# A change to a kernel

A Trainium2 kernel in Tile. Each change is traced through the code before it is run; then its result is given, and at the end why.

## The inputs

From the reference program:

~~~python
D_MODEL = 1024
BATCH = 1
SEQ = 256
DEPTH = 2
CHUNK = 64
Q_BLOCK = 128
NORM_EPS = 1e-6
MLA_HEADS = 8
MLA_Q_LORA = 512
MLA_KV_LORA = 256
MLA_NOPE = 128
MLA_ROPE = 64
MLA_V = 128
MLA_WIDTH = MLA_HEADS * MLA_V
ROPE_BASE = 10000.0
RWKV_HEAD = 64
RWKV_HEADS = D_MODEL // RWKV_HEAD
RWKV_WIDTH = RWKV_HEADS * RWKV_HEAD
RWKV_DECAY_LORA = 64
RWKV_AAA_LORA = 64
RWKV_SHIFT_COLS = 3 * RWKV_WIDTH + RWKV_DECAY_LORA + RWKV_AAA_LORA
RWKV_GN_EPS = 64e-5
GLA_HEADS = 4
GLA_KEY_WIDTH = D_MODEL // 2
GLA_WIDTH = D_MODEL
GLA_DK = GLA_KEY_WIDTH // GLA_HEADS
GLA_DV = GLA_WIDTH // GLA_HEADS
GLA_GATE_LORA = 16
GLA_GATE_NORM = 16.0
IN_SIZES = (
    MLA_Q_LORA, MLA_KV_LORA, MLA_ROPE, MLA_WIDTH,
    RWKV_SHIFT_COLS, RWKV_WIDTH,
    GLA_KEY_WIDTH, GLA_KEY_WIDTH, GLA_WIDTH, GLA_GATE_LORA, GLA_WIDTH,
    D_MODEL, D_MODEL, D_MODEL,
)
N_IN = sum(IN_SIZES)
kernel_name = "hybrid_mla_rwkv7_gla_stream_block"
_first_inputs = setup_inputs
~~~

The reference program's inputs, by name, type and shape:

~~~text
x: float32 [1, 256, 1024]
c: float32 [1, 1024]
positions: int32 [1, 256]
ada_w: float32 [2, 1024, 3072]
ada_b: float32 [2, 3072]
norm_pre: float32 [2, 1024]
norm_post: float32 [2, 1024]
w_in: float32 [2, 1024, 12240]
rwkv_mu: float32 [2, 3200]
mla_q_norm: float32 [2, 512]
mla_kv_norm: float32 [2, 256]
mla_w_uq: float32 [2, 512, 1536]
mla_w_ukv: float32 [2, 256, 2048]
mla_w_o: float32 [2, 1024, 1024]
rwkv_w0: float32 [2, 1024]
rwkv_w2: float32 [2, 64, 1024]
rwkv_a0: float32 [2, 1024]
rwkv_a2: float32 [2, 64, 1024]
rwkv_k_k: float32 [2, 1024]
rwkv_k_a: float32 [2, 1024]
rwkv_r_k: float32 [2, 16, 64]
rwkv_ln_w: float32 [2, 1024]
rwkv_ln_b: float32 [2, 1024]
rwkv_w_o: float32 [2, 1024, 1024]
gla_w2: float32 [2, 16, 512]
gla_b: float32 [2, 512]
gla_norm: float32 [2, 256]
gla_w_o: float32 [2, 1024, 1024]
w_out: float32 [2, 1024, 1024]
~~~

## The kernel

This version passes the check below. Parts that the changes do not touch are left out, as marked.

~~~python
import math
from contextlib import ExitStack
import numpy as np
import concourse.bass as bass
import concourse.tile as tile
from concourse import mybir
from concourse._compat import with_exitstack
F32 = mybir.dt.float32
BF16 = mybir.dt.bfloat16
F32R = mybir.dt.float32r
I32 = mybir.dt.int32
AF = mybir.ActivationFunctionType
ALU = mybir.AluOpType
AX = mybir.AxisListType
PSUM = bass.MemoryType.PSUM
DRAM = bass.MemoryType.DRAM
P = 128
T = 256
D = 1024
KD = 8
# ... lines 21 to 25 left out
GLA_SCALE = 128 ** -0.5
# ... lines 27 to 33 left out
S_GQ, S_GK, S_GV, S_GZ, S_GATE_C = 7, 9, 11, 15, 19
S_CQ, S_CKV, S_MZ, S_GATE_A, S_RZ, S_GATE_B = 29, 31, 32, 36, 40, 44
# ... lines 36 to 42 left out
CHUNK = 1024
# ... lines 44 to 55 left out
        hi = Fraction(round(f * 4096), 4096)
# ... lines 57 to 77 left out
):
    nc = tc.nc
    V, A, G, PE = nc.vector, nc.scalar, nc.gpsimd, nc.tensor
# ... lines 81 to 86 stand in the diff
    ps_m = ctx.enter_context(tc.tile_pool(name="ps_m", bufs=3, space=PSUM))
    xsrc = [x.rearrange("(i p) d -> i p d", p=P), dram.tile([2, P, D], F32, tag="x1", name="x1", bufs=1)]
# ... lines 89 to 103 left out
    ident = cut(P)
    gmask = cut(128)
    amask = cut(P)
    halfsel = cut(2)
    sgn = cut(1)
    one_b = cut(1)
    ifreq = cut(1)
    eps6 = cut(1)
    gneps = cut(1)
# ... lines 113 to 115 left out
    def sums(ps, src, sel):
        for half in range(2):
            PE.matmul(ps[:, half], src[:, half * P:(half + 1) * P], sel, start=True, stop=True)
    def to_rows(pool, src, n, nm):
        hl = pool.tile([P, 2, 2, n], F32R, tag=f"hl{n}", name=f"hl{nm}", bufs=2)
        V.tensor_copy(hl[:, :, 0], src)
        V.tensor_sub(hl[:, :, 1], src, hl[:, :, 0].bitcast(F32))
        ps = ps_m.tile([2 * n, T], F32, tag="m", name=f"ptr{nm}")
        for half in range(2):
            PE.matmul(
                ps[:, half * P:(half + 1) * P], hl[:, half].rearrange("p a b -> p (a b)").bitcast(F32), ident,
                start=True, stop=True)
        rows = pool.tile([2 * n, T], F32R, tag=f"rows{n}", name=f"rows{nm}", bufs=2)
        A.copy(rows, ps)
        return rows
    def spread(ps, rows, j, sel):
# ... lines 132 to 137 stand in the diff
        with tc.tile_pool(name="rope", bufs=1, reuse_waits="tile") as rp:
            posi = rp.tile([P, T], I32, name="posi")
# ... lines 140 to 179 left out
        L = Layer()
        L.par = const.tile([P, NPAR], F32, tag="par", name=f"par{l}", bufs=2)
        nc.sync.dma_start(L.par, par[l])
        L.mod = const.tile([P, 24], F32, tag="mod", name=f"mod{l}", bufs=2)
        L.der = const.tile([P, 25 + 8 + 8 + 8], F32, tag="der", name=f"der{l}", bufs=2)
        L.s1 = const.tile([P, 8], F32, tag="s1", name=f"s1_{l}", bufs=2)
        L.gcol = const.tile([P, 8], F32, tag="gcol", name=f"gcol{l}", bufs=2)
        L.p = lambda n, i=0, w=1: L.par[:, POFF[n] + i:POFF[n] + i + w]
        return L
    def derive(L):
        mu0 = POFF["mu_l"]
        G.tensor_scalar(L.der[:, 0:25], L.par[:, mu0:mu0 + 25], -1.0, 1.0, ALU.mult, ALU.add)
        G.tensor_scalar(L.der[:, 25:41], L.par[:, POFF["w0"]:POFF["w0"] + 16], 0.5, None, ALU.mult)
        G.tensor_scalar(L.der[:, 41:49], L.p("k_a", 0, 8), -1.0, 1.0, ALU.mult, ALU.add)
        L.omm = lambda n, i: L.der[:, POFF[n] - mu0 + i:POFF[n] - mu0 + i + 1]
# ... lines 195 to 200 stand in the diff
    since = [0]
    def interleave():
# ... lines 203 to 206 left out
    def ada_part(L, l, slots, pool=None):
# ... lines 208 to 218 left out
    def start(L, hl, firsts, order):
        hhi, hlo = hl
# ... lines 221 to 224 left out
        xn = pp.tile([P, KD, T], F32, name="xn0")
# ... lines 226 to 228 left out
        for n, src, pool, tag in firsts:
# ... lines 230 to 234 left out
        ss = ps_m.tile([P, T], F32, tag="m", name="ss0")
        for s in range(4):
            sq = pp.tile([P, 2, T], F32, tag="sq", name="sq0", bufs=2)
# ... lines 238 to 241 left out
        A.activation(ri, ss, AF.Sqrt, scale=1.0 / D, bias=eps6)
        V.reciprocal(ri, ri)
        for s in range(4):
            x2 = xn[:, 2 * s:2 * s + 2]
            V.tensor_mul(x2, x2, ri.unsqueeze(1).broadcast_to([P, 2, T]))
# ... lines 247 to 253 stand in the diff
            if what == "a":
                k = len(ks)
# ... lines 256 to 261 left out
            else:
                n, src = firsts[len(slots)][:2]
                w = pp.tile([P, 2, CHUNK], F32, name=f"w_{n}")
                for i in range(2):
                    nc.sync.dma_start(w[:, i], src[:, i * CHUNK:(i + 1) * CHUNK])
                early[n] = banks[len(slots)]
                slots.append((w, early[n]))
# ... lines 269 to 275 stand in the diff
        V.tensor_add(L.mod[:, sc], L.mod[:, sc], L.p("ada_b", 8 + k0, k1 - k0))
        V.scalar_tensor_tensor(L.s1[:, sh], L.mod[:, sc], 1.0, L.p("norm_pre", k0, k1 - k0), ALU.add, ALU.mult)
# ... lines 278 to 280 left out
    def weights(src, name, n=2048, pool=None, sub=None):
# ... lines 282 to 285 left out
                hi, lo = [wts.tile([P, CHUNK], F32R, tag=t, name=f"{t}_{name}", bufs=4) for t in ("hi", "lo")]
            else:
                hi, lo = [pool.tile([P, CHUNK], F32R, name=f"{t}{c}_{name}") for t in ("hi", "lo")]
# ... lines 289 to 294 left out
    def dense(ps, w, kt, i, act):
        ah, al = act
        at = i * kt * P
        hi, lo = w[at // CHUNK]
# ... lines 299 to 319 stand in the diff
    def dense_pair(src, name, act, **how):
        if name in early:
            return early.pop(name)
        w = weights(src, name, **how)
        ps = ps_d.tile([P, 2, T], F32, tag="d", name=f"ps_{name}")
# ... lines 325 to 327 left out
    def split(hi, lo, src, scale=None):
        if scale is None:
            A.copy(hi, src)
            V.tensor_sub(lo, src, hi.bitcast(F32))
        else:
            A.activation(hi, src, AF.Copy, scale=scale)
            V.scalar_tensor_tensor(lo, src, scale, hi.bitcast(F32), ALU.mult, ALU.subtract)
# ... lines 335 to 337 left out
        A.activation(r, r, AF.Sqrt, scale=inv, bias=eps6)
        V.reciprocal(r, r)
        rows = to_rows(pool, r, 1, nm)
        ps = ps_m.tile([P, T], F32, tag="m", name=f"ri{nm}")
        spread(ps, rows, 0, pick1)
        return ps
    def norm_rows(pp, parts, nm):
# ... lines 345 to 349 left out
        A.activation(sm[:, 2:3], sm[:, 2:3], AF.Sqrt, scale=1.0 / D, bias=eps6)
        V.reciprocal(sm[:, 2:3], sm[:, 2:3])
        return sm[:, 2:3]
# ... lines 353 to 364 stand in the diff
    def prenorm(L, hl, pp, xr, i):
        hhi, hlo = hl
# ... lines 367 to 369 left out
        for half in range(2):
# ... lines 371 to 373 left out
            hT = pp.tile([P, 4, P], F32, tag="hT", name="hT", bufs=2)
            for pr in range(2):
                for k in (2 * pr, 2 * pr + 1):
                    kk = half * 4 + k
                    if k % 2:
                        A.activation(hT[:, k], ps[:, k], AF.Identity, scale=L.s1[:, kk:kk + 1], bias=L.mod[:, kk:kk + 1])
# ... lines 380 to 386 stand in the diff
    def rw_prep(L, l, qp, h, sh):
        R = Layer()
        R.vs = rw.tile([P, 4, T], F32, tag="vs", name=f"vs{l}{qp}", bufs=2)
        R.AR = rw.tile([P, 4, 8, 2, 32], F32, tag="AR", name=f"AR{l}{qp}")
        R.BK = rw.tile([P, 4, 8, 2, 32], F32, tag="BK", name=f"BK{l}{qp}")
        R.GC = rw.tile([P, 4, 8], F32, tag="GC", name=f"GC{l}{qp}")
# ... lines 393 to 399 stand in the diff
            ks = rp.tile([P, 4, T], F32, name="ks")
            k2 = rp.tile([P, 4, T], F32, name="k2")
            rs = rp.tile([P, 4, T], F32, name="rs")
            G.memset(E1[:, :, :, 0:1], 1.0)
            for s in range(2):
# ... lines 405 to 423 left out
                    cum.rearrange("p g (c t) -> p (g c) t", t=32), AF.Exp)
                A.activation(E2[:, g2], cum, AF.Exp, scale=-1.0)
# ... lines 426 to 434 stand in the diff
                    g = 2 * s + i
                    j = qp * 4 + g
# ... lines 437 to 461 stand in the diff
                V.tensor_mul(k2[:, g2], k2[:, g2], bc)
                G.tensor_mul(av[:, g2], av[:, g2], k2[:, g2])
# ... lines 464 to 466 left out
                ar = R.AR[:, g2].rearrange("p g c s t -> p (g c) s t")
                bk = R.BK[:, g2].rearrange("p g c s t -> p (g c) s t")
                V.scalar_tensor_tensor(ar[:, :, s], v3(k2[:, g2]), -1.0, e1[:, :, 0:32], ALU.mult, ALU.mult)
# ... lines 470 to 480 stand in the diff
    def rw_chain(L, l, qp, R, orw, rc):
        n = f"{l}{qp}"
        Gm = rc.tile([P, 8, 2, 2, 64], F32, name="Gm")
        for c4 in range(2):
# ... lines 485 to 501 left out
        for g2 in range(2):
# ... lines 503 to 507 left out
        Bb = rc.tile([P, 32, 32], F32, tag="s4", name="Bb", bufs=2)
        for pr in range(2):
# ... lines 510 to 512 left out
        Xb = rc.tile([P, 16, 32], F32, tag="s4", name="Xb", bufs=2)
        G.memset(Xb, 0.0)
        for pr in range(2):
# ... lines 516 to 527 left out
        Xs = rc.tile([P, 8, 2, 32], F32, name="Xs")
        for pr in range(2):
# ... lines 530 to 532 left out
        Y = rc.tile([P, 8, 2, 64], F32, tag="s4", name="Y", bufs=2)
        STs = [rc.tile([P, 4, 2, 64], F32, name=f"ST{i}") for i in range(2)]
        vals = [rc.tile([P, 2, 2, 2, 64], F32, name=f"vals{i}") for i in range(2)]
        for t in STs + vals:
            G.memset(t, 0.0)
        ST = None
        def rows(g2, x):
            return slice(64 * g2 + 32 * x, 64 * g2 + 32 * x + 32)
        def chan(qi):
            return slice(64 * qi, 64 * qi + 64)
        pairs = [(g2, gh) for g2 in range(2) for gh in range(2)]
        def by_token(ch):
            pt = ps_c.tile([P, 3, P], F32, tag="c", name="ptok")
            tk = None
            bks = rc.tile([P, 3 * P], F32, tag="bks", name="bks", bufs=1)
            bk, bv = bks[:, 0:2 * P], bks[:, 2 * P:3 * P]
            G.tensor_copy(bv.rearrange("p (g t) -> p g t", g=4), R.vs[:, :, 32 * ch:32 * ch + 32])
            PE.transpose(pt[:, 2], bv, ident)
            if ch < 7:
                G.tensor_mul(
                    bk.rearrange("p (g t) -> p g t", g=4), R.BK[:, :, ch].rearrange("p g s t -> p g (s t)"),
                    R.GC[:, :, ch:ch + 1].broadcast_to([P, 4, 64]))
                for gh in range(2):
                    PE.transpose(pt[:, gh], bk[:, gh * P:(gh + 1) * P], ident)
                tk = rc.tile([P, 2, P], F32, tag="tok", name="tok", bufs=2)
            for g2, gh in pairs:
                g = 2 * gh + g2
                A.copy(
                    vals[ch % 2][rows(g2, 1 - gh), :, gh, g2],
                    pt[32 * g:32 * g + 32, 2].rearrange("p (q v) -> p q v", q=2))
            if tk is not None:
# ... lines 564 to 674 stand in the diff
            else:
                V.scalar_tensor_tensor(tg, tg, 1.0, po, ALU.add, ALU.mult)
                (V if b == 2 and s == 3 else G).tensor_add(m, m, tg)
    def gla_gates(L, l, krgl, gp):
# ... lines 679 to 685 stand in the diff
            pg = ps_m.tile([P, 2, T], F32, tag="m", name="pg")
            for i in range(2):
                hd = 2 * s + i
# ... lines 689 to 691 left out
        A.activation(ab, ab, AF.Exp, scale=-1.0)
        A.activation(ab, ab, AF.Ln, bias=one_b)
        G.tensor_sub(mn, mn, ab)
        cum = big("cum")
        for hd in range(4):
            V.tensor_tensor_scan(cum[:, hd], m64, mn[:, hd], 0.0, ALU.mult, ALU.add)
        e1, e2, ke = big("e1"), big("e2"), big("ke")
        c4 = cum.rearrange("p h (c t) -> p (h c) t", t=64)
        A.activation(e1, cum, AF.Exp, scale=1.0 / 16)
        A.activation(e2, cum, AF.Exp, scale=-1.0 / 16)
        G.tensor_sub(
            ke.rearrange("p h (c t) -> p (h c) t", t=64),
            c4[:, :, 63:64].broadcast_to([P, 16, 64]), c4)
        A.activation(ke, ke, AF.Exp, scale=1.0 / 16)
# ... lines 706 to 712 stand in the diff
            return gp.tile([P, 2, T], F32, tag="g2", name=name, bufs=3)
        e1, e2, ke, el = gates
        qd = big("qd")
# ... lines 716 to 727 stand in the diff
        ks, qs = far[:, 0], far[:, 1]
        G.tensor_mul(ks[:, :, 0:64], kte[:, :, 0:64], el3[:, :, 1:2].broadcast_to([P, 4, 64]))
        G.tensor_copy(ks[:, :, 64:128], kte[:, :, 64:128])
        G.tensor_copy(qs[:, :, 0:64], qd[:, :, 128:192])
        G.tensor_mul(qs[:, :, 64:128], qd[:, :, 192:256], el3[:, :, 2:3].broadcast_to([P, 4, 64]))
        at = gp.tile([P, 2, 4, P], F32, tag="g4", name="at", bufs=6)
        for st in range(2):
# ... lines 735 to 739 left out
            for hd in range(4):
                PE.matmul(
                    px[:, hd], kte[:, hd, st * P:st * P + 64], qd[:, hd, st * P + 64:(st + 1) * P],
# ... lines 743 to 755 stand in the diff
            else:
                w = weights(win[l, S_GV + hd], f"gv{l}{hd}")
                ps = ps_d.tile([P, 2, T], F32, tag="d", name="ps_gv")
                for st in range(2):
# ... lines 760 to 765 stand in the diff
            V.tensor_copy(S, kv)
            po = ps_m.tile([P, 2, T], F32, tag="m", name="po")
            for dt in range(2):
                dc = slice(dt * P, (dt + 1) * P)
                PE.matmul(po[:, dt, 0:P], v[:, 0, dc], at[:, 0, hd], start=True, stop=True)
# ... lines 771 to 780 stand in the diff
        rn = to_rows(gp, rn, 4, f"g{l}")
        hi = [gp.tile([P, 4, T], F32R, tag="g4", name=f"ghi{i}", bufs=6) for i in range(2)]
        lo = [gp.tile([P, 4, T], F32R, tag="g4", name=f"glo{i}", bufs=6) for i in range(2)]
        for hd in range(4):
            o = og[hd // 2][:, 2 * (hd % 2):2 * (hd % 2) + 2]
            bc = ps_m.tile([P, T], F32, tag="m", name="gbc")
# ... lines 787 to 799 stand in the diff
                return mp.tile([P, 2, T], dt, tag=tag, name=name, bufs=slots[tag])
# ... lines 801 to 810 stand in the diff
            def compress(slot, npair, inv, gname, nm):
                cx, sqs = [], []
                ss = ps_m.tile([P, 2, npair], F32, tag="m", name=f"ss{nm}")
                for s in range(npair):
                    ps = dense_pair(win[l, slot + s], f"{nm}{l}{s}", h)
                    cx.append(pair("cx", "cx"))
# ... lines 817 to 823 stand in the diff
                for s in range(npair):
# ... lines 825 to 829 left out
                    else:
                        parts = rw.tile([P, 2, 2, T], F32R, tag="vs", name=f"ckvp{l}", bufs=2)
                        his.append(parts[:, 0])
# ... lines 833 to 838 stand in the diff
            qn, qr, kn, vm = [], [], [], []
            for s in range(3):
                w = weights(uq[l, s], f"uq{l}{s}")
                for e in range(2):
# ... lines 843 to 845 left out
                    if s < 2:
                        qt = pair("qn", "qk")
                        A.copy(qt, ps)
# ... lines 849 to 864 stand in the diff
                    ps = ps_d.tile([P, 2, T], F32, tag="d", name="ps_uk")
# ... lines 866 to 870 left out
                for st in range(2):
# ... lines 872 to 874 left out
                    A.copy(t, ps)
                    vm.append(t)
# ... lines 877 to 882 stand in the diff
                blocks = [(scs[i][:, cols], i, slice(qt * P, (qt + 1) * P), slice(0, P * (qt + 1)))
                          for qt, cols in ((0, slice(0, P)), (1, slice(P, 384))) for i in range(2)]
# ... lines 885 to 896 left out
                    pr = mp.tile([P, 384], F32, tag="pr", name="pr", bufs=2)
# ... lines 898 to 928 left out
    def rwkv_out(L, l, h, orw, pool):
        hi = rw.tile([P, KD, T], F32R, tag="AR", name=f"rhi{l}")
        lo = rw.tile([P, KD, T], F32R, tag="BK", name=f"rlo{l}")
        zss = [silu2(pool, win[l, S_RZ + s], f"rz{l}{s}", h, "mz", 6) for s in range(4)]
        for s in range(4):
            s2 = slice(2 * s, 2 * s + 2)
            zs = zss[s]
            V.tensor_mul(zs, zs, orw[:, s2])
            split(hi[:, s2], lo[:, s2], zs)
        return hi, lo
    def finish(L, Ln, l, h, merged, roh, fp):
# ... lines 940 to 947 left out
        m2 = [fp.tile([P, KD, T], F32R, name=f"m2{t}") for t in ("hi", "lo")]
# ... lines 949 to 963 left out
        hl = None if Ln is None else new_h(l + 1)
        for i in range(2):
# ... lines 966 to 974 left out
            if Ln is not None:
                nc.scalar.dma_start(xsrc[l + 1][i], xo[i])
                prenorm(Ln, hl, fp, xo[i], i)
                if i == 0:
                    early_v[l + 1] = rw.tile([P, 2, 2, T], F32, tag="vs", name=f"v{l + 1}", bufs=2)
                    evs = []
                    for hd in range(2):
# ... lines 982 to 988 stand in the diff
    L = load_params(0)
    hl = new_h(0)
    with tc.tile_pool(name="pre", bufs=1, side="right", reuse_waits="tile") as pp:
        ct = pp.tile([P, D], F32, tag="adaw", name="ct", bufs=8)
        A.activation(ct, cb, AF.Tanh, scale=0.5)
        V.scalar_tensor_tensor(cb, ct, 1.0, cb, ALU.add, ALU.mult)
        start(L, hl, (
            ("lora0", win[0, S_LORA], ps_d, "d"), ("rk000", win[0, S_RK[0]], ps_d, "d"),
            ("rk001", win[0, S_RK[0] + 1], ps_c, "c"), ("rr000", win[0, S_RR[0]], ps_c, "c"),
            ("rr001", win[0, S_RR[0] + 1], ps_d, "d"), ("rv000", win[0, S_RV[0]], ps_m, "m"),
# ... lines 999 to 1005 stand in the diff
        krgl = lay.tile([P, T], F32, tag="krgl", name=f"krgl{l}")
        orw = rw.tile([P, KD, T], F32, tag="orw", name=f"orw{l}")
        ps = dense_pair(win[l, S_LORA], f"lora{l}", h)
# ... lines 1009 to 1012 left out
        gp = glap.enter_context(tc.tile_pool(name=f"gla{l}", bufs=1, side="right", reuse_waits="tile"))
        gates = gla_gates(L, l, krgl, gp)
# ... lines 1015 to 1021 stand in the diff
            if l + 1 < DEPTH:
# ... lines 1023 to 1037 stand in the diff
                interleave()
            hl = finish(L, Ln, l, h, merged, roh, fp)
        L = Ln
def _perm_r():
    idx = np.empty(1024, np.int64)
    for qp in range(2):
# ... lines 1044 to 1052 left out
    cq, ckv, kr, mz = 0, 512, 768, 832
    rr, rk, rv, wl, al, rz = 1856, 2880, 3904, 4928, 4992, 5056
    gq, gk, gv, gl, gz = 6080, 6592, 7104, 8128, 8144
# ... lines 1056 to 1078 left out
    ident = np.eye(128, dtype=f)
# ... lines 1080 to 1097 left out
    win = i["w_in"][:, :, np.maximum(cols, 0)]
# ... lines 1099 to 1103 left out
    wo = np.stack([i["gla_w_o"], i["mla_w_o"], i["rwkv_w_o"][:, r]], 1)
# ... lines 1105 to 1129 left out
def kernel(**inputs):
# ... lines 1131 to 1134 left out
    for name, a in _layout(inputs).items():
        a = np.ascontiguousarray(a)
        arrays[f"in_{name}_dram"] = a
        args.append(nc.dram_tensor(f"in_{name}_dram", a.shape, mybir.dt.from_np(a.dtype), kind="ExternalInput").ap())
    args.append(nc.dram_tensor("out_0_dram", (256, 1024), F32, kind="ExternalOutput").ap())
# ... lines 1140 to 1143 left out
~~~

## The check

Each version is built for the chip and then run in the instruction-level simulator with its race detector on. The run must end, and the outputs must be finite and agree with the reference within bounds. A version can fail by a data race, a semaphore race, a deadlock, NaN or inf, wrong values, a read of memory that it has not written, or a refusal by the build. The simulator fills memory that was never written with NaN and refuses most reads of bytes that still belong to an earlier tile. Tile gives a tile its slot at its first write; tiles of one tag take their slots in the order in which the code first writes them, while other ready work may be reordered; a deadlock over slots is found when the kernel is built. The race detector takes semaphore waits and drains, with what follows from them, as order. Queue order serves between TensorE's matmuls and transposes, except in the row-tile case below; on another engine it does not order a compute instruction's write after an earlier compute instruction's read, whatever the distance. It also counts as data races, when nothing orders them, two engines on one PSUM bank and 32-partition quadrant, reads included; two matmuls from different row tiles of one tiling mode into one bank and quadrant; and two Pool instructions in which different Q7 cores both read or both write the same 16 partitions, the cores being counted from each operand's start partition. A wait on an engine's compute instruction covers its earlier compute instructions. Most reads of SBUF or PSUM bytes last written under another tensor's name are refused, padding included.

## Change 1, to the kernel above

~~~diff
--- before.py
+++ after.py
@@ -81,6 +81,7 @@
     const = ctx.enter_context(tc.tile_pool(name="const", bufs=1))
     wts = ctx.enter_context(tc.tile_pool(name="wts", bufs=2))
     lay = ctx.enter_context(tc.tile_pool(name="lay", bufs=1))
+    skew = lay.tile([P, 48], F32, name="skew")
     dram = ctx.enter_context(tc.tile_pool(name="dram", bufs=2, space=DRAM))
     ps_d = ctx.enter_context(tc.tile_pool(name="ps_d", bufs=3, space=PSUM))
     ps_c = ctx.enter_context(tc.tile_pool(name="ps_c", bufs=2, space=PSUM))
@@ -132,6 +133,7 @@
         PE.matmul(ps, sel[:, j:j + 1].broadcast_to([sel.shape[0], P]), rows, start=True, stop=True)
     def spread2(ps, rows, j):
         PE.matmul(ps, pick8[:, j:j + 2].rearrange("p a b -> p (a b)"), rows, start=True, stop=True)
+    G.memset(skew, 0.0)
     cosT = const.tile([P, T], F32, name="cosT")
     sinT = const.tile([P, T], F32, name="sinT")
     def rope_tables():
@@ -195,6 +197,9 @@
         L.hw0 = lambda j: L.der[:, 25 + j:26 + j]
         L.ha0 = lambda j: L.der[:, 33 + j:34 + j]
         L.omka = lambda j: L.der[:, 41 + j:42 + j]
+    last = [None]
+    def behind():
+        return tc.issue_after(last[0].ins)
     pending = []
     def ada_later(every, steps):
         pending.extend((every, f) for f in steps)
@@ -247,7 +252,7 @@
         slots, ks = [], []
         def mm(w, ps, k):
             for i in range(2):
-                PE.matmul(
+                last[0] = PE.matmul(
                     ps[:, i], w[:, i, k * P:(k + 1) * P], xn[:, k],
                     start=False, stop=i == 1 and k == KD - 1)
         for what in order:
@@ -269,7 +274,7 @@
                 for k in ks:
                     mm(*slots[-1], k)
         for k in range(KD):
-            split(hhi[:, :, k], hlo[:, :, k], xn[:, k].rearrange("p (a b) -> p a b", a=2))
+            split(hhi[:, k], hlo[:, k], xn[:, k])
     def ada_in(L, k0=0, k1=8):
         sh, sc = slice(k0, k1), slice(8 + k0, 8 + k1)
         V.tensor_add(L.mod[:, sh], L.mod[:, sh], L.p("ada_b", k0, k1 - k0))
@@ -299,21 +304,15 @@
         at %= CHUNK
         seq = [(w_, a_, k) for k in range(kt) for w_, a_ in ((hi, ah), (hi, al), (lo, ah))]
         for i, (wt, act, k) in enumerate(seq):
-            a = act(k)
-            PE.matmul(
-                ps if len(a.shape) == 2 else ps.rearrange("p (a b) -> p a b", a=2),
-                wt[:, at + k * P:at + (k + 1) * P], a,
-                start=i == 0, stop=i == len(seq) - 1,
-            )
+            last[0] = PE.matmul(
+                ps, wt[:, at + k * P:at + (k + 1) * P], act(k), start=i == 0, stop=i == len(seq) - 1)
     def dense_tok(ps, w, kt, n, act, st):
         ah, al = act
         seq = [(j, a_, k) for k in range(kt) for j, a_ in ((0, ah), (0, al), (1, ah))]
         for i, (j, act, k) in enumerate(seq):
-            a = act(k)
             wt = w[k * n // CHUNK][j]
-            PE.matmul(
-                ps, a[:, st * P:(st + 1) * P] if len(a.shape) == 2 else a[:, st],
-                wt[:, k * n % CHUNK:k * n % CHUNK + n],
+            last[0] = PE.matmul(
+                ps, act(k)[:, st * P:(st + 1) * P], wt[:, k * n % CHUNK:k * n % CHUNK + n],
                 start=i == 0, stop=i == len(seq) - 1,
             )
     early, early_v = {}, {}
@@ -353,12 +352,9 @@
     def halves(ap):
         return [ap[:, 0:512], ap[:, 512:D]]
     def new_h(l):
-        hhi = lay.tile([P, 2, KD, P], F32R, tag="hhi", name=f"hhi{l}")
-        hlo = lay.tile([P, 2, KD, P], F32R, tag="hlo", name=f"hlo{l}")
+        hhi = lay.tile([P, KD, T], F32R, tag="hhi", name=f"hhi{l}")
+        hlo = lay.tile([P, KD, T], F32R, tag="hlo", name=f"hlo{l}")
         return hhi, hlo
-    def halves_of(hl):
-        hi, lo = hl
-        return (lambda k: hi[:, :, k]), (lambda k: lo[:, :, k])
     def parts_of(hl):
         hi, lo = hl
         return (lambda k: hi[:, k]), (lambda k: lo[:, k])
@@ -380,7 +376,8 @@
                     else:
                         V.tensor_scalar(hT[:, k], ps[:, k], L.s1[:, kk:kk + 1], L.mod[:, kk:kk + 1], ALU.mult, ALU.add)
                 ks = slice(half * 4 + 2 * pr, half * 4 + 2 * pr + 2)
-                split(hhi[:, i, ks], hlo[:, i, ks], hT[:, 2 * pr:2 * pr + 2])
+                rows = slice(i * P, (i + 1) * P)
+                split(hhi[:, ks, rows], hlo[:, ks, rows], hT[:, 2 * pr:2 * pr + 2])
     def shifted(L, dst, ps, name, i):
         A.activation(dst, ps, AF.Identity, scale=L.omm(name, i))
         V.scalar_tensor_tensor(dst[:, 1:T], ps[:, 0:T - 1], L.p(name, i), dst[:, 1:T], ALU.mult, ALU.add)
@@ -393,7 +390,7 @@
         n = f"{l}{qp}"
         with tc.tile_pool(name=f"rp{n}", bufs=1, side="right", reuse_waits="tile") as rp:
             lora = rp.tile([P, 512], F32, name="lora")
-            nc.sync.dma_start(lora, w2a2[l, :, qp * 512:(qp + 1) * 512])
+            nc.scalar.dma_start(lora, w2a2[l, :, qp * 512:(qp + 1) * 512])
             E1 = rp.tile([P, 4, 8, 33], F32, name="E1")
             E2 = rp.tile([P, 4, T], F32, name="E2")
             av = rp.tile([P, 4, T], F32, name="av")
@@ -426,9 +423,16 @@
                 G.tensor_scalar(av[:, g2], ta, 0.5, 0.5, ALU.mult, ALU.add)
             G.tensor_copy(R.GC, E1[:, :, :, 32])
             ssk = ps_m.tile([P, 2, 8], F32, tag="m", name="ssk")
+            def pair_sums(ps, src, s):
+                with behind():
+                    for i in range(2):
+                        g = 2 * s + i
+                        sums(ps[:, :, 2 * g:2 * g + 2], src[:, i], halfsel)
             for s in range(2):
                 g2 = slice(2 * s, 2 * s + 2)
                 ps = dense_pair(win[l, S_RK[qp] + s], f"rk{n}{s}", h)
+                if s:
+                    pair_sums(ssk, sq, 0)
                 kam = rp.tile([P, 2, T], F32, tag="t2", name="kam", bufs=3)
                 sq = rp.tile([P, 2, T], F32, tag="t2", name="sq", bufs=3)
                 for i in range(2):
@@ -437,25 +441,27 @@
                     shifted(L, ks[:, g], ps[:, i], "mu_k", j)
                     G.tensor_scalar(k2[:, g], ks[:, g], L.p("k_k", j), None, ALU.mult)
                     A.activation(sq[:, i], k2[:, g], AF.Square)
-                    sums(ssk[:, :, 2 * g:2 * g + 2], sq[:, i], halfsel)
                     G.tensor_scalar(kam[:, i], av[:, g], L.p("k_a", j), L.omka(j), ALU.mult, ALU.add)
                 V.tensor_mul(ks[:, g2], ks[:, g2], kam)
-            rn = rp.tile([P, 2, 8], F32, name="rn")
-            A.activation(rn, ssk, AF.Sqrt)
-            V.tensor_scalar_max(rn, rn, 1e-12)
-            V.reciprocal(rn, rn)
-            rn = to_rows(rp, rn, 8, f"rn{n}")
             bonp = ps_m.tile([P, 2, 8], F32, tag="m", name="bonp")
             for s in range(2):
                 g2 = slice(2 * s, 2 * s + 2)
                 ps = dense_pair(win[l, S_RR[qp] + s], f"rr{n}{s}", h)
+                if s == 0:
+                    pair_sums(ssk, sq, 1)
+                    rn = rp.tile([P, 2, 8], F32, name="rn")
+                    A.activation(rn, ssk, AF.Sqrt)
+                    V.tensor_scalar_max(rn, rn, 1e-12)
+                    V.reciprocal(rn, rn)
+                    rn = to_rows(rp, rn, 8, f"rn{n}")
+                else:
+                    pair_sums(bonp, br, 0)
                 br = rp.tile([P, 2, T], F32, tag="t2", name="br", bufs=3)
                 for i in range(2):
                     g = 2 * s + i
                     j = qp * 4 + g
                     shifted(L, rs[:, g], ps[:, i], "mu_r", j)
                     V.scalar_tensor_tensor(br[:, i], rs[:, g], L.p("r_k", j), ks[:, g], ALU.mult, ALU.mult)
-                    sums(bonp[:, :, 2 * g:2 * g + 2], br[:, i], halfsel)
                 bc = ps_m.tile([P, 2, T], F32, tag="m", name="bc")
                 for i in range(2):
                     spread2(bc[:, i], rn, 2 * (2 * s + i))
@@ -470,11 +476,13 @@
                 V.tensor_mul(ar[:, :, 1 - s], v3(rs[:, g2]), e1[:, :, 1:33])
                 G.tensor_mul(bk[:, :, s], v3(av[:, g2]), v3(E2[:, g2]))
                 G.tensor_mul(bk[:, :, 1 - s], v3(ks[:, g2]), v3(E2[:, g2]))
-            bon = rp.tile([P, 2, 8], F32, name="bon")
-            A.copy(bon, bonp)
-            R.bon = to_rows(rw, bon, 8, f"bon{n}")
             for s in range(2):
                 ps = dense_pair(win[l, S_RV[qp] + s], f"rv{n}{s}", h)
+                if s == 0:
+                    pair_sums(bonp, br, 1)
+                    bon = rp.tile([P, 2, 8], F32, name="bon")
+                    A.copy(bon, bonp)
+                    R.bon = to_rows(rw, bon, 8, f"bon{n}")
                 for i in range(2):
                     shifted(L, R.vs[:, 2 * s + i], ps[:, i], "mu_v", qp * 4 + 2 * s + i)
         return R
@@ -564,111 +572,121 @@
                 A.copy(tk, pt[:, 0:2])
             return tk
         ahead = by_token(0)
-        for ch in range(8):
-            last = ch == 7
-            tk = ahead
-            val = vals[ch % 2]
-            def of_state(ps, s):
-                if ST is not None:
+        def steps():
+            nonlocal ahead, ST
+            for ch in range(8):
+                last = ch == 7
+                tk = ahead
+                val = vals[ch % 2]
+                def of_state(ps, s):
+                    if ST is not None:
+                        for g2, gh in pairs:
+                            PE.matmul(
+                                ps[rows(g2, gh)].rearrange("p q v -> p (q v)"), R.AR[:, 2 * gh + g2, ch, s ^ gh],
+                                ST[:, 2 * gh + g2].rearrange("p q v -> p (q v)"), start=True, stop=False)
+                def of_chunk(ps, s, r, g2, gh, qi):
+                    t = 32 * (s ^ gh)
+                    PE.matmul(
+                        ps[rows(g2, gh), qi], Gm[r, ch, qi, gh, t:t + 32], val[r, qi, gh, g2],
+                        start=ST is None, stop=ST is None or qi == 1)
+                z = ps_c.tile([P, 2, 64], F32, tag="c", name="z")
+                of_state(z, 0)
+                for qi in range(2):
+                    for g2, gh in pairs:
+                        of_chunk(z, 0, rows(g2, 1 - gh), g2, gh, qi)
+                zs = rc.tile([P, 2, 64], F32, tag="zs", name="zs", bufs=2)
+                V.tensor_copy(zs, z)
+                u = ps_c.tile([P, 2, 64], F32, tag="c", name="u")
+                for qi in range(2):
                     for g2, gh in pairs:
                         PE.matmul(
-                            ps[rows(g2, gh)].rearrange("p q v -> p (q v)"), R.AR[:, 2 * gh + g2, ch, s ^ gh],
-                            ST[:, 2 * gh + g2].rearrange("p q v -> p (q v)"), start=True, stop=False)
-            def of_chunk(ps, s, r, g2, gh, qi):
-                t = 32 * (s ^ gh)
-                PE.matmul(
-                    ps[rows(g2, gh), qi], Gm[r, ch, qi, gh, t:t + 32], val[r, qi, gh, g2],
-                    start=ST is None, stop=ST is None or qi == 1)
-            z = ps_c.tile([P, 2, 64], F32, tag="c", name="z")
-            of_state(z, 0)
-            for qi in range(2):
+                            u[rows(g2, gh), qi], Xs[rows(g2, gh), ch, qi], zs[rows(g2, gh), qi],
+                            start=True, stop=True)
                 for g2, gh in pairs:
-                    of_chunk(z, 0, rows(g2, 1 - gh), g2, gh, qi)
-            zs = rc.tile([P, 2, 64], F32, tag="zs", name="zs", bufs=2)
-            V.tensor_copy(zs, z)
-            u = ps_c.tile([P, 2, 64], F32, tag="c", name="u")
-            for qi in range(2):
-                for g2, gh in pairs:
-                    PE.matmul(
-                        u[rows(g2, gh), qi], Xs[rows(g2, gh), ch, qi], zs[rows(g2, gh), qi],
-                        start=True, stop=True)
-            for g2, gh in pairs:
-                V.tensor_copy(val[rows(g2, gh), :, gh, g2], u[rows(g2, gh)])
-            if not last:
-                ahead = by_token(ch + 1)
-                sp = ps_c.tile([P, 4, 64], F32, tag="c", name="sp")
-                for gh in range(2):
-                    for qi in range(2):
-                        PE.matmul(
-                            sp[chan(qi), 2 * gh:2 * gh + 2].rearrange("p g v -> p (g v)"), tk[:, gh, chan(qi)],
-                            val[:, qi, gh].rearrange("p g v -> p (g v)"), start=True, stop=True)
-                STn = STs[ch % 2]
-                if ST is None:
-                    for qi in range(2):
-                        V.tensor_copy(STn[chan(qi), :, qi], sp[chan(qi)])
-                else:
-                    gst = rc.tile([P, 4, 64], F32, tag="gst", name="gst", bufs=1)
-                    for qi in range(2):
-                        G.tensor_mul(
-                            gst[chan(qi)], ST[chan(qi), :, qi],
-                            R.GC[chan(qi), :, ch:ch + 1].broadcast_to([64, 4, 64]))
-                    for qi in range(2):
-                        V.tensor_add(STn[chan(qi), :, qi], sp[chan(qi)], gst[chan(qi)])
-            y = ps_c.tile([P, 2, 64], F32, tag="c", name="y")
-            of_state(y, 1)
-            for qi in range(2):
-                for g2, gh in pairs:
-                    of_chunk(y, 1, chan(g2), g2, gh, qi)
-            A.copy(Y[:, ch], y)
-            if not last:
-                ST = STn
-        mean = rc.tile([P, 16], F32, name="mean")
-        var = rc.tile([P, 16], F32, name="var")
-        Yh = Y.rearrange("p c q v -> p (c q) v")
-        V.tensor_reduce(mean, Yh, AX.X, ALU.add)
-        V.tensor_scalar_mul(mean, mean, 1.0 / 64)
-        V.tensor_sub(Yh, Yh, mean.unsqueeze(2).broadcast_to([P, 16, 64]))
-        ysq = rc.tile([P, 16, 64], F32, tag="s4", name="ysq", bufs=2)
-        A.activation(ysq, Yh, AF.Square)
-        V.tensor_reduce(var, ysq, AX.X, ALU.add)
-        A.activation(var, var, AF.Sqrt, scale=1.0 / 64, bias=gneps)
-        V.reciprocal(var, var)
-        V.tensor_mul(Yh, Yh, var.unsqueeze(2).broadcast_to([P, 16, 64]))
-        for c4 in range(2):
-            ps = ps_c.tile([P, 4, P], F32, tag="c", name="yT")
-            for cc in range(4):
-                PE.transpose(ps[:, cc], Y[:, 4 * c4 + cc].rearrange("p q d -> p (q d)"), ident)
-            for g in range(4):
-                j = qp * 4 + g
-                A.activation(
-                    orw[:, j, c4 * P:(c4 + 1) * P].rearrange("p (c t) -> p c t", t=32),
-                    ps[:, :, rows(g % 2, g // 2)], AF.Identity, scale=L.p("ln_w", j), bias=L.p("ln_b", j))
-        for s in range(2):
-            bc = ps_c.tile([P, 2, T], F32, tag="c", name="bc2")
-            for i in range(2):
-                spread2(bc[:, i], R.bon, 2 * (2 * s + i))
-            bv = rc.tile([P, 2, T], F32, tag="vb", name="bv", bufs=2)
-            V.tensor_mul(bv, R.vs[:, 2 * s:2 * s + 2], bc)
-            o = orw[:, qp * 4 + 2 * s:qp * 4 + 2 * s + 2]
-            G.tensor_add(o, o, bv)
+                    V.tensor_copy(val[rows(g2, gh), :, gh, g2], u[rows(g2, gh)])
+                if not last:
+                    ahead = by_token(ch + 1)
+                    sp = ps_c.tile([P, 4, 64], F32, tag="c", name="sp")
+                    for gh in range(2):
+                        for qi in range(2):
+                            PE.matmul(
+                                sp[chan(qi), 2 * gh:2 * gh + 2].rearrange("p g v -> p (g v)"), tk[:, gh, chan(qi)],
+                                val[:, qi, gh].rearrange("p g v -> p (g v)"), start=True, stop=True)
+                    STn = STs[ch % 2]
+                    if ST is None:
+                        for qi in range(2):
+                            V.tensor_copy(STn[chan(qi), :, qi], sp[chan(qi)])
+                    else:
+                        gst = rc.tile([P, 4, 64], F32, tag="gst", name="gst", bufs=1)
+                        for qi in range(2):
+                            G.tensor_mul(
+                                gst[chan(qi)], ST[chan(qi), :, qi],
+                                R.GC[chan(qi), :, ch:ch + 1].broadcast_to([64, 4, 64]))
+                        for qi in range(2):
+                            V.tensor_add(STn[chan(qi), :, qi], sp[chan(qi)], gst[chan(qi)])
+                y = ps_c.tile([P, 2, 64], F32, tag="c", name="y")
+                of_state(y, 1)
+                for qi in range(2):
+                    for g2, gh in pairs:
+                        of_chunk(y, 1, chan(g2), g2, gh, qi)
+                A.copy(Y[:, ch], y)
+                if not last:
+                    ST = STn
+            mean = rc.tile([P, 16], F32, name="mean")
+            var = rc.tile([P, 16], F32, name="var")
+            Yh = Y.rearrange("p c q v -> p (c q) v")
+            V.tensor_reduce(mean, Yh, AX.X, ALU.add)
+            V.tensor_scalar_mul(mean, mean, 1.0 / 64)
+            V.tensor_sub(Yh, Yh, mean.unsqueeze(2).broadcast_to([P, 16, 64]))
+            ysq = rc.tile([P, 16, 64], F32, tag="s4", name="ysq", bufs=2)
+            A.activation(ysq, Yh, AF.Square)
+            V.tensor_reduce(var, ysq, AX.X, ALU.add)
+            A.activation(var, var, AF.Sqrt, scale=1.0 / 64, bias=gneps)
+            V.reciprocal(var, var)
+            V.tensor_mul(Yh, Yh, var.unsqueeze(2).broadcast_to([P, 16, 64]))
+            for c4 in range(2):
+                ps = ps_c.tile([P, 4, P], F32, tag="c", name="yT")
+                for cc in range(4):
+                    PE.transpose(ps[:, cc], Y[:, 4 * c4 + cc].rearrange("p q d -> p (q d)"), ident)
+                for g in range(4):
+                    j = qp * 4 + g
+                    A.activation(
+                        orw[:, j, c4 * P:(c4 + 1) * P].rearrange("p (c t) -> p c t", t=32),
+                        ps[:, :, rows(g % 2, g // 2)], AF.Identity, scale=L.p("ln_w", j), bias=L.p("ln_b", j))
+            for s in range(2):
+                bc = ps_c.tile([P, 2, T], F32, tag="c", name="bc2")
+                for i in range(2):
+                    spread2(bc[:, i], R.bon, 2 * (2 * s + i))
+                bv = rc.tile([P, 2, T], F32, tag="vb", name="bv", bufs=2)
+                V.tensor_mul(bv, R.vs[:, 2 * s:2 * s + 2], bc)
+                o = orw[:, qp * 4 + 2 * s:qp * 4 + 2 * s + 2]
+                G.tensor_add(o, o, bv)
+        return steps
     def silu2(pool, src, name, h, tag, bufs=2):
         ps = dense_pair(src, name, h)
         t = pool.tile([P, 2, T], F32, tag=tag, name="tz", bufs=bufs)
         A.activation(t, ps, AF.Tanh, scale=0.5)
         V.scalar_tensor_tensor(t, t, 1.0, ps, ALU.add, ALU.mult)
         return t
-    def project(pool, l, b, gate_slot, h, oh, merged, tag, bufs=2, ahead=1):
+    def project(pool, l, b, gate_slot, h, oh, merged, tag, bufs=2, ahead=1, hooks=()):
         def gate(s):
             pg = dense_pair(win[l, gate_slot + s], f"gt{l}{b}{s}", h)
             tg = pool.tile([P, 2, T], F32, tag=tag, name="tg", bufs=bufs)
             A.activation(tg, pg, AF.Tanh, scale=0.5)
             return tg
+        hooks = dict(hooks)
         tgs = [gate(s) for s in range(ahead)]
         for s in range(4):
             if s + ahead < 4:
                 tgs.append(gate(s + ahead))
             tg = tgs[s]
+            if ("gate", s) in hooks:
+                with behind():
+                    hooks["gate", s]()
             po = dense_pair(wo[l, b, s], f"wo{l}{b}{s}", oh)
+            if ("wo", s) in hooks:
+                with behind():
+                    hooks["wo", s]()
             m = merged[:, 2 * s:2 * s + 2]
             if b == 0:
                 V.scalar_tensor_tensor(m, tg, 1.0, po, ALU.add, ALU.mult)
@@ -679,7 +697,7 @@
         def big(name):
             return gp.tile([P, 4, T], F32, tag="g4", name=name, bufs=6)
         w2 = gp.tile([P, 512], F32, tag="g2", name="gw2", bufs=3)
-        nc.sync.dma_start(w2[64:80], gw2[l])
+        nc.scalar.dma_start(w2[64:80], gw2[l])
         ab = big("ab")
         mn = big("mn")
         for s in range(2):
@@ -706,7 +724,7 @@
         el = gp.tile([P, 16], F32, name="el")
         G.tensor_copy(el, e1.rearrange("p h (c t) -> p (h c) t", t=64)[:, :, 63])
         return e1, e2, ke, el
-    def gla(L, l, h, gates, merged, gp):
+    def gla(L, l, h, gates, merged, gp, steps):
         def big(name):
             return gp.tile([P, 4, T], F32, tag="g4", name=name, bufs=6)
         def small(name):
@@ -716,12 +734,15 @@
         for s in range(2):
             g2 = slice(2 * s, 2 * s + 2)
             ps = dense_pair(win[l, S_GQ + s], f"gq{l}{s}", h)
-            V.scalar_tensor_tensor(qd[:, g2], ps, GLA_SCALE, e1[:, g2], ALU.mult, ALU.mult)
+            A.activation(qd[:, g2], ps, AF.Copy, scale=GLA_SCALE)
+            V.tensor_mul(qd[:, g2], qd[:, g2], e1[:, g2])
         for s in range(2):
             g2 = slice(2 * s, 2 * s + 2)
             ps = dense_pair(win[l, S_GK + s], f"gk{l}{s}", h)
-            V.tensor_mul(e2[:, g2], e2[:, g2], ps)
-            V.tensor_mul(ke[:, g2], ke[:, g2], ps)
+            kk = small("kk")
+            A.copy(kk, ps)
+            V.tensor_mul(e2[:, g2], e2[:, g2], kk)
+            V.tensor_mul(ke[:, g2], ke[:, g2], kk)
         ki, kte = e2, ke
         el3 = el.rearrange("p (h c) -> p h c", c=4)
         far = gp.tile([P, 2, 4, P], F32, tag="g4", name="far", bufs=6)
@@ -743,13 +764,12 @@
                     start=True, stop=True)
             V.tensor_mul(at[:, st], pa, amask.unsqueeze(1).broadcast_to([P, 4, P]))
             A.copy(at[0:64, st, :, 64:128], px)
-        kt = gp.tile([P, 4, P], F32, name="kt")
-        pk = ps_m.tile([P, 4, P], F32, tag="m", name="pk")
-        for hd in range(4):
-            PE.transpose(pk[:, hd], ks[:, hd], ident)
-        A.copy(kt, pk)
         og = [big(f"og{i}") for i in range(2)]
         ss = ps_m.tile([P, 2, 4], F32, tag="m", name="gss")
+        sqs = []
+        def row_sums(hd):
+            with behind():
+                sums(ss[:, :, hd:hd + 1], sqs[hd][:, 0], one_b)
         for hd in range(4):
             if l in early_v and hd < 2:
                 v = early_v[l][:, hd]
@@ -760,6 +780,15 @@
                     dense_tok(ps[:, st], w, KD, 256, h, st)
                 v = gp.tile([P, 2, T], F32, tag="v", name="v", bufs=2)
                 A.copy(v, ps)
+            if hd == 0:
+                with behind():
+                    kt = gp.tile([P, 4, P], F32, name="kt")
+                    pk = ps_m.tile([P, 4, P], F32, tag="m", name="pk")
+                    for hd in range(4):
+                        PE.transpose(pk[:, hd], ks[:, hd], ident)
+                    A.copy(kt, pk)
+            else:
+                row_sums(hd - 1)
             kv = ps_m.tile([P, T], F32, tag="m", name="kv")
             PE.matmul(kv, kt[:, hd], v[:, 0], start=True, stop=True)
             S = gp.tile([P, T], F32, tag="S", name="S", bufs=2)
@@ -771,10 +800,12 @@
                 PE.matmul(po[:, dt, P:T], v[:, 1, dc], at[:, 1, hd], start=True, stop=False)
                 PE.matmul(po[:, dt, P:T], S[:, dc], qs[:, hd], start=False, stop=True)
             sq = small("gsq")
+            sqs.append(sq)
             A.activation(sq, po, AF.Square)
             V.tensor_copy(og[hd // 2][:, 2 * (hd % 2):2 * (hd % 2) + 2], po)
-            G.tensor_add(sq[:, 0], sq[:, 0], sq[:, 1])
-            sums(ss[:, :, hd:hd + 1], sq[:, 0], one_b)
+            V.tensor_add(sq[:, 0], sq[:, 0], sq[:, 1])
+        zss = [silu2(gp, win[l, S_GZ], f"gz{l}0", h, "g2", 3)]
+        row_sums(3)
         rn = gp.tile([P, 2, 4], F32, name="grn")
         A.activation(rn, ss, AF.Sqrt, scale=1.0 / 256, bias=eps6)
         V.reciprocal(rn, rn)
@@ -787,13 +818,14 @@
             spread(bc, rn, hd, pick4)
             for dt in range(2):
                 V.scalar_tensor_tensor(o[:, dt], o[:, dt], L.p("gla_norm", dt), bc, ALU.mult, ALU.mult)
-            zs = silu2(gp, win[l, S_GZ + hd], f"gz{l}{hd}", h, "g2", 3)
-            G.tensor_mul(o, o, zs)
+            if hd:
+                zss.append(silu2(gp, win[l, S_GZ + hd], f"gz{l}{hd}", h, "g2", 3))
+            G.tensor_mul(o, o, zss[hd])
             s2 = slice(2 * (hd % 2), 2 * (hd % 2) + 2)
             split(hi[hd // 2][:, s2], lo[hd // 2][:, s2], o)
         oh = ((lambda k: hi[k // 4][:, k % 4]), (lambda k: lo[k // 4][:, k % 4]))
-        project(gp, l, 0, S_GATE_C, h, oh, merged, "g2", 3)
-    def mla(L, l, h, krgl, merged, filler):
+        project(gp, l, 0, S_GATE_C, h, oh, merged, "g2", 3, hooks={("wo" if l == 0 else "gate", 0): steps})
+    def mla(L, l, h, krgl, merged, filler, steps):
         with tc.tile_pool(name=f"mla{l}", bufs=1, side="right", reuse_waits="tile") as mp:
             slots = {"cx": 3, "rot": 2, "cv": 4, "qk": 6}
             def pair(name, tag, dt=F32):
@@ -801,10 +833,11 @@
             def rotate(ps, name):
                 a = pair("rota", "rot")
                 b = pair("rotb", "rot")
-                V.tensor_mul(a, ps, cosT.unsqueeze(1).broadcast_to([P, 2, T]))
+                A.copy(a, ps)
                 for q in range(4):
                     src, dst = slice(32 * (q ^ 1), 32 * (q ^ 1) + 32), slice(32 * q, 32 * q + 32)
-                    V.tensor_mul(b[dst], ps[src], sinT[src].unsqueeze(1).broadcast_to([32, 2, T]))
+                    V.tensor_mul(b[dst], a[src], sinT[src].unsqueeze(1).broadcast_to([32, 2, T]))
+                V.tensor_mul(a, a, cosT.unsqueeze(1).broadcast_to([P, 2, T]))
                 r = pair(name, "cx")
                 G.tensor_add(r, a, b)
                 return r
@@ -817,7 +850,7 @@
                     A.copy(cx[s], ps)
                     sq = pair("csq", "rot")
                     A.activation(sq, ps, AF.Square)
-                    G.tensor_add(sq[:, 0], sq[:, 0], sq[:, 1])
+                    V.tensor_add(sq[:, 0], sq[:, 0], sq[:, 1])
                     sums(ss[:, :, s:s + 1], sq[:, 0], one_b)
                 ri = rms_row(mp, ss, inv, nm)
                 his, los = [], []
@@ -833,6 +866,16 @@
                         los.append(parts[:, 1])
                     split(his[s], los[s], cx[s])
                 return (lambda k: his[k // 2][:, k % 2]), (lambda k: los[k // 2][:, k % 2])
+            pk = ps_m.tile([P, T], F32, tag="m", name="pkr")
+            for q in range(2):
+                PE.matmul(pk[64 * q:64 * q + 64], ident[0:64, 0:64], krgl[0:64, :], start=True, stop=True)
+            kr = mp.tile([P, T], F32, tag="kr", name="kr", bufs=1)
+            krb = pair("krb", "rot")[:, 0]
+            V.tensor_mul(kr, pk, cosT)
+            for q in range(4):
+                src, dst = slice(32 * (q ^ 1), 32 * (q ^ 1) + 32), slice(32 * q, 32 * q + 32)
+                V.tensor_mul(krb[dst], pk[src], sinT[src])
+            G.tensor_add(kr, kr, krb)
             cq = compress(S_CQ, 2, 1.0 / 512, "q_norm", "cq")
             ckv = compress(S_CKV, 1, 1.0 / 256, "kv_norm", "ckv")
             zss = [silu2(mp, win[l, S_MZ + s], f"mz{l}{s}", h, "mz", 6) for s in range(2)]
@@ -849,16 +892,6 @@
                         qn.append(qt)
                     else:
                         qr.append(rotate(ps, "qr"))
-            pk = ps_m.tile([P, T], F32, tag="m", name="pkr")
-            for q in range(2):
-                PE.matmul(pk[64 * q:64 * q + 64], ident[0:64, 0:64], krgl[0:64, :], start=True, stop=True)
-            kr = mp.tile([P, T], F32, tag="kr", name="kr", bufs=1)
-            krb = pair("krb", "rot")[:, 0]
-            V.tensor_mul(kr, pk, cosT)
-            for q in range(4):
-                src, dst = slice(32 * (q ^ 1), 32 * (q ^ 1) + 32), slice(32 * q, 32 * q + 32)
-                V.tensor_mul(krb[dst], pk[src], sinT[src])
-            G.tensor_add(kr, kr, krb)
             def keys_values(n):
                 w = weights(ukv[l, 2 * n], f"uk{l}{n}", 1024)
                 for e in range(2):
@@ -877,6 +910,8 @@
             his, los = [], []
             for n in range(2):
                 keys_values(n)
+            with behind():
+                steps()
             for s in range(4):
                 po = None
                 scs = [ps_m.tile([P, 384], F32, tag="m", name="sc") for _ in range(2)]
@@ -982,7 +1017,7 @@
                         w = weights(win[l + 1, S_GV + hd], f"gv{l + 1}{hd}")
                         evs.append((w, ps_d.tile([P, 2, T], F32, tag="d", name="ps_gv")))
                 for hd, (w, ps) in enumerate(evs):
-                    dense_tok(ps[:, i], w, KD, 256, halves_of(hl), i)
+                    dense_tok(ps[:, i], w, KD, 256, parts_of(hl), i)
                     if i == 1:
                         A.copy(early_v[l + 1][:, hd], ps)
         return hl
@@ -999,7 +1034,7 @@
         ), "aWaWaWaWaWaWaa")
     rw = ctx.enter_context(tc.tile_pool(name="rw", bufs=1))
     for l in range(DEPTH):
-        h = halves_of(hl)
+        h = parts_of(hl)
         derive(L)
         merged = lay.tile([P, KD, T], F32, tag="merged", name=f"merged{l}")
         sh = lay.tile([P, T], F32, tag="sh", name=f"sh{l}")
@@ -1015,7 +1050,7 @@
         R = rw_prep(L, l, 0, h, sh)
         Ln = None
         with tc.tile_pool(name=f"rc{l}0", bufs=1, reuse_waits="tile") as rc:
-            rw_chain(L, l, 0, R, orw, rc)
+            steps = rw_chain(L, l, 0, R, orw, rc)
             if l == 0:
                 ada_later(4, [lambda s=s, L=L: ada_part(L, 0, (s,)) for s in range(8, 12)])
                 ada_later(1, [lambda L=L: ada_gate(L)])
@@ -1023,15 +1058,15 @@
                 Ln = load_params(l + 1)
                 ada_later(6, [lambda s=s, L=Ln, l=l: ada_part(L, l + 1, (s,)) for s in range(12)])
                 ada_later(1, [lambda L=Ln: ada_in(L), lambda L=Ln: ada_gate(L)])
-            gla(L, l, h, gates, merged, gp)
+            gla(L, l, h, gates, merged, gp, steps)
             glap.close()
             if l == 0:
                 rope_tables()
             R = rw_prep(L, l, 1, h, sh)
         with tc.tile_pool(name=f"rc{l}1", bufs=1, reuse_waits="tile") as rc:
-            rw_chain(L, l, 1, R, orw, rc)
+            steps = rw_chain(L, l, 1, R, orw, rc)
             roh = []
-            mla(L, l, h, krgl, merged, lambda pool: roh.extend(rwkv_out(L, l, h, orw, pool)))
+            mla(L, l, h, krgl, merged, lambda pool: roh.extend(rwkv_out(L, l, h, orw, pool)), steps)
         with tc.tile_pool(name=f"fin{l}", bufs=1, side="right", reuse_waits="tile") as fp:
             while pending:
                 since[0] = 99
~~~

### Trace

1. The hunks, in diff order.
- 81/132: new `skew` [P,48] F32 in `lay`, memset by Pool.
- 195/247/299: `last[0]` records a PE matmul; `behind()` opens `tc.issue_after`. `dense` and `dense_tok` index 2-D operands only.
- 269/353/380/982/999: `hhi`/`hlo` become [P,KD,T]; `halves_of` gives way to `parts_of`.
- 393/679: two loads move from sync to scalar queues.
- 426–476: `pair_sums` delays the `ssk` and `bonp` sums; tag "t2", PSUM tag "m".
- 564: the chain loop becomes `steps`, returned; `project` gains hooks.
- 706–787: `gla` takes `steps`; q and k are copied through ScalarE; the `kt` transposes move inside the head loop; `row_sums` is delayed; `zss` list.
- 801–877: `rotate` changes and the `kr` block moves; `steps()` runs in `mla`.
- 1015–1023: the call sites.

2. `skew`: 192 bytes per partition, written by `G.memset(skew, 0.0)`, never read. Nothing depends on its value.

3. Do the new h shapes agree everywhere? `start` splits `xn[:, k]` [P,256] into `hhi[:, k]` [P,256]. `prenorm` writes `hhi[:, ks, rows]` as [P,2,128] from `hT[:, 2 * pr:2 * pr + 2]` [P,2,128]. `dense` passes `act(k)` [P,256] to a 256-wide `ps`. `dense_tok` takes columns `st * P:(st + 1) * P`. The early v at i=0 reads columns 0–127 only, just written by `prenorm` i=0. The shapes agree.

4. Is `last[0]` always set before `behind()`? At layer 0 `mm` in `start` sets it, then every `dense`. Inside `steps` the line `last = ch == 7` binds a local of `steps`, so it does not touch the outer list; `nonlocal ahead, ST` names two locals of `rw_chain`. Both bindings resolve.

5. `pair_sums` trips. s=0 makes `kam`, `sq`; at s=1 `pair_sums(ssk, sq, 0)` precedes the rebinding of `sq`, writing columns 0:4. At rr s=0 it takes the second `sq`, columns 4:8, before `A.activation(rn, ssk, AF.Sqrt)`. `bonp` is filled the same way at rr s=1 and rv s=0, before `A.copy(bon, bonp)`. All eight columns of each are written before the read. At layer 0 `rv000` holds one of three "m" banks; `ssk` and the `ptr` of rn fill the other two, then `bc`, `bonp`, `bc` follow as readers finish. No cycle of slots appears in the printed lines.

6. Does postponing `steps` let a tile die early? `R.vs`, AR, BK and GC belong to `rw`; in `gla` the hook runs before `rw_prep(L, l, 1, ...)` rewrites them, and `rc` is still open. In `mla`, `ckvp` takes the second "vs" slot while vs{l}1 is live, and vs{l}0 was read out by the earlier `steps`. `rwkv_out` needs AR after `steps`, which is called before the `for s in range(4)` loop. This order holds.

7. Scalar-queue loads: `lora` and `w2[64:80]` keep their destinations; the Trainium skill's DMA page says both issuing engines use the same hardware generation, and completion is by semaphore, which Tile emits. Closed.

8. Now the `gla` head loop. The outer header is `for hd in range(4):`. For hd=0 v is made, then:
`if hd == 0:` / `with behind():` / `for hd in range(4):` / `PE.transpose(pk[:, hd], ks[:, hd], ident)`.
Does the inner loop disturb the outer index? `with` opens no Python scope and the inner loop sits in the body of `gla` itself, not in a nested function, so it binds the same `hd`. After it, hd is 3 for the rest of outer trip 0.

9. Outer trip 0 by hand, with hd=3 below the transposes. `PE.matmul(kv, kt[:, hd], v[:, 0], ...)` uses kt[:,3] with the v of head 0. `at[:, 0, hd]` and `qs[:, hd]` are head 3's. The store `og[hd // 2][:, 2 * (hd % 2):2 * (hd % 2) + 2]` becomes `og[1][:, 2:4]`. `sqs.append(sq)` appends index 0 anyway.
Trip 1: the iterator gives hd=1; `row_sums(0)`; the store goes to `og[0][:, 2:4]`. Trip 2: `og[1][:, 0:2]`. Trip 3: `og[1][:, 2:4]` again, over trip 0's data.
The set of og slices written is og[0] 2:4, og[1] 0:2 and 2:4. `og[0][:, 0:2]` is written by no trip.

10. Is `og[0][:, 0:2]` written elsewhere before use? `og = [big(f"og{i}") for i in range(2)]` only makes the tiles, tag "g4" with six slots. No memset is printed, and the lines between the store and the final loop are all in the diff except the few left out after `bc` is made. The final loop at hd=0 takes `o = og[hd // 2][:, 2 * (hd % 2):2 * (hd % 2) + 2]`, that is `og[0][:, 0:2]`, and `V.scalar_tensor_tensor(o[:, dt], o[:, dt], L.p("gla_norm", dt), bc, ...)` reads it in place, 2 × 256 fp32 = 2048 bytes per partition. The slot came from an earlier "g4" tile (such as `ab`, `mn` or `cum`) or was never written. The og0 name covers only its upper half. So the read meets bytes another tile last wrote, or unwritten memory; either is refused or NaN. This happens at layer 0 on every schedule.

11. Remaining places, briefly. `gsq` has three "g2" slots; each `row_sums(hd - 1)` is traced before the next `gsq` is written, and `row_sums(3)` follows one `silu2` tile. `ss` first appears at trip 1 after `pk`, `kv` and `po`, which are released by their copies. In `rotate`, `a[src]` and `sinT[src]` start in one quadrant. The `kr` block uses "rot" before `csq` and reads `krgl`, already written for the gates. No earlier fault appears.

12. Weighing. Wrong head data in trip 0 would also give wrong values, but those surface only when outputs are compared, while the read of `og[0][:, 0:2]` is met first, during layer 0, and is certain. Neither a race nor a slot cycle was found ahead of it. The forecast is a failure by reading memory that this tile never had written.

Verdict before the run: it reads memory that it has not written, or goes out of bounds (chance of passing: 3 in 100).

### Result

The version read memory that it had not written, or went out of bounds.

~~~text
RuntimeError: Attempt to read data for sbuf tensor og0_1150 (id: 180) accessed memory that's potentially conflicting with
  - e2_406 (line 698, id: 62)
~~~

## Trying a fix

Steps 8 to 10 found this fault. `og0_1150` is the tile whose lower half no trip stores; `e2_406` is the earlier "g4" owner of its slot. The repair must give the transposes an index of their own, keeping them delayed. No other printed loop rebinds its outer index.

~~~diff
--- before.py
+++ after.py
@@ -785,6 +785,6 @@
                     kt = gp.tile([P, 4, P], F32, name="kt")
                     pk = ps_m.tile([P, 4, P], F32, tag="m", name="pk")
-                    for hd in range(4):
-                        PE.transpose(pk[:, hd], ks[:, hd], ident)
+                    for kh in range(4):
+                        PE.transpose(pk[:, kh], ks[:, kh], ident)
                     A.copy(kt, pk)
             else:
~~~

With `kh` in the transposes, trip 0 keeps `hd` at 0, so `og[0][:, 0:2]` is stored and each head meets its own `kt`, `at` and `qs`. No tile, slot or instruction count changes. The remaining risk is a second fault hidden so far: the delayed `steps` inside `project` and `mla`, which the failed run may not have reached. Their slots and operands look consistent in the printed lines. Chance of passing: 84 in 100.

The patched version passed the check.

The run confirms that the index of its own, `kh`, removes the refused read and that the delayed `steps` hide no second fault that the check finds; it was not run on a chip. The patch cures the fault: `hd` stays the head's index. It adds no order, gives up no part of the change and leaves the transposes under `behind()`. Hunks such as the queue moves were not tested alone, so none is proven.

## Why change 1 failed

The rule that decides the case is the checker's, as the message shows: most reads of bytes last written under another tile's name are refused, and VectorE's read of `og[0][:, 0:2]` is one of them. Before the change the transposes' own `for hd in range(4):` stood ahead of the head loop, where the index it left behind was harmless. By the code a chip would be harmed too: head 0's output is never stored, and stale data is scaled in its place (not run).

The trace in hindsight. Steps 8 and 9 decided it, and their slices recount correctly.

Step 10: "except the few left out after `bc` is made" is false; the diff goes straight on with `spread(bc, rn, hd, pick4)`, and none is left out. Its "or was never written" is false too: `ab`, `mn`, `cum`, `e1`, `e2` and `ke` are six earlier "g4" tiles for six slots. The message settles "refused or NaN" as refused.

Step 6 says that `rw_prep` for the second half "rewrites them", `R.vs` included; "vs" has `bufs=2`, so at layer 0 it takes the other slot.

The order of `rwkv_out` in step 6 and `krgl` "already written" in step 11 rest on left-out lines; the passing run found no fault there. The wrong head data of step 12 has the same cause and is gone from the patched version.

To carry over. When a block is moved into a Python loop, compare its loop variables with the enclosing one: a `with` block hides nothing, and a reused name changes every later use of that name in the trip. List the slices that all trips write against the slices read afterwards.
